# A change to a kernel

A Trainium2 kernel in raw Bass. Each change is traced through the code before it is run; then its result is given, and at the end why.

## The inputs

From the reference program:

~~~python
D_MODEL = 1024
BATCH = 1
SEQ = 256
DEPTH = 2
GRID_W = 64
CTX_LEN = 256
HEAD_DIM = 64
MIX_HEADS = D_MODEL // HEAD_DIM
A_Q_HEADS = MIX_HEADS // 2
A_KV_HEADS = A_Q_HEADS // 4
B_Q_HEADS = MIX_HEADS - A_Q_HEADS
B_KV_HEADS = B_Q_HEADS // 4
WINDOW = 128
BLOCK = 128
NA_ROWS = 8
NA_COLS = 16
NA_QCOLS = 16
NA_KCOLS = NA_QCOLS + NA_COLS
C_HEADS = D_MODEL // (2 * HEAD_DIM)
C_V_DIM = 2 * HEAD_DIM
D_FF = 4 * D_MODEL
ROPE_THETA = 10000.0
EPS = 1e-6
A_QW = A_Q_HEADS * HEAD_DIM
A_KVW = A_KV_HEADS * HEAD_DIM
B_QW = B_Q_HEADS * HEAD_DIM
B_KVW = B_KV_HEADS * HEAD_DIM
EVEN_WIDTHS = (A_QW, A_KVW, A_KVW, B_QW, B_KVW, B_KVW)
EVEN_IN = A_QW + 2 * A_KVW + B_QW + 2 * B_KVW
EVEN_OUT = A_QW + B_QW
C_QKW = C_HEADS * 2 * HEAD_DIM
C_VW = C_HEADS * C_V_DIM
ODD_IN = 2 * C_QKW + C_VW
A_HEADS = 6
A_NOPE = 64
A_ROPE = 32
A_V = 64
Q_LORA = 768
KV_LORA = 256
B_HEADS = 6
DILATED_PATTERNS = ((128, 1), (512, 4), (2048, 16))
C_HEADS_2 = 4
IDX_HEADS = 8
IDX_DIM = 64
def setup_inputs(seed=0):
    out = dict(first_inputs(seed))
    for name, value in second_inputs(seed + 1).items():
        if name != "x":
            out[name + "_2"] = value
    return out
def setup_inputs(seed=0):
    import zlib
    import numpy as np
    out = dict(_drawn_inputs(seed))
    spreads = {}
    factors = {'norm1_g': 5.11,
     'a_sink': 8.0,
     'b_rpb': 8.0,
     'lam_q1': 8.0,
     'lam_k1': 3.142,
     'lam_q2': 3.138,
     'subln_g': 6.192,
     'b_ada_2': 5.642,
     'q_norm_g_2': 8.0,
     'kv_norm_g_2': 8.0}
    for name, (base, spread) in spreads.items():
        noise = np.random.default_rng([zlib.crc32(name.encode()), seed]).standard_normal(out[name].shape)
        drawn = base * np.exp(spread * noise) if base else spread * noise
        out[name] = jnp.asarray(drawn.astype(out[name].dtype))
    for name, factor in factors.items():
        out[name] = (out[name] * factor).astype(out[name].dtype)
    return out
~~~

## The kernel

This version passes the check below. Parts that the changes do not touch are left out, as marked.

~~~python
import math
from contextlib import ExitStack
import concourse.bass as bass
import numpy as np
from concourse import mybir
F32 = mybir.dt.float32
F32R = mybir.dt.float32r
ALU = mybir.AluOpType
ACT = mybir.ActivationFunctionType
AX = mybir.AxisListType
P = 128
D = 1024
KT = D // P
N = 256
# ... lines 15 to 17 left out
ADA_N = 384
# ... lines 19 to 25 left out
C_ID, C_ONE, C_RQ, C_RM = 0, 128, 256, 384
C_COS, C_SIN, C_COSM, C_SINM = 512, 768, 1024, 1280
C_WIN, C_NBR, C_CAU = 1536, 2048, 2560
# ... lines 29 to 43 left out
B2_FM2 = 14
B2_UNITS = B2_FM1 + B2_FM2 + 6 + KT + 6 + 1 + 1 + KT
UNITS = U_B2 + 2 * B2_UNITS
ADA_UNITS = 12 * KT
def program(nc, wall, aall, const, prm, xin, rpb, ali, out):
    with ExitStack() as top:
        def sb(name, shape, dt=F32, scope=top):
            return scope.enter_context(nc.sbuf_tensor(name, shape, dt))
        sems = {}
        def sem(name):
            if name not in sems:
                sems[name] = top.enter_context(nc.semaphore(name))
            return sems[name]
        ps = top.enter_context(nc.psum_tensor("ps", [P, 8, 512], F32))
        X = sb("X", [P, KT, 2 * N])
        raw = sb("raw", [P, SLOTS, 1024])
        whi = sb("whi", [P, SLOTS, 1024], F32R)
# ... lines 61 to 67 stand in the diff
        SC = sb("SC", [P, 24, 8])
        small = sb("small", [P, 2, 16])
        lam = sb("lam", [P, 8])
        nsink = sb("nsink", [P, 8])
        mhalf = sb("mhalf", [P, 1])
        ident = cst[:, C_ID:C_ID + P]
        ones = cst[:, C_ONE:C_ONE + P]
        E = wk1[:, :, :].rearrange("p (g r) n -> p g r n", g=2)
        PT = wk2[:, :, :].rearrange("p (g r) n -> p g r n", g=2)
        SQ = wk1
        Y = wk2[:, 0:2, :]
        M = wk2[:, 2:4, :]
# ... lines 80 to 95 left out
        V1 = sb("V1", [P, 4, D], F32, s1)
        OY = sb("OY", [P, 8, N], F32, s1)
# ... lines 98 to 108 left out
        GT = sb("GT", [P, KT, N], F32, b2)
# ... lines 110 to 114 left out
        AL = sb("AL", [P, 10, 384], F32, b2)
        MO = sb("MO", [P, 2, P], F32, b2)
# ... lines 117 to 124 left out
        SB = sb("SB", [P, 4, 384], F32, sbx)
# ... lines 126 to 130 left out
        KOFF, KLEN = (0, P), (P, 2 * P)
# ... lines 132 to 148 left out
        norms = {}
# ... lines 150 to 155 left out
        norms["fin"] = Norm(xt, 8, 256, D, [(0, *mod(8, 2, 2, 0))], Gd, ready=[("mlp_added", 65)],
                            keep=(lambda k: X[:, k, 0:N], lambda k: par[:, P_FIN + k:P_FIN + k + 1], None))
        for l in range(2):
# ... lines 159 to 166 left out
            norms[f"ln{l}"] = Norm(xt, 8, 256, D, [(0, *mod(9, 2, 2, 24))] if l == 0 else [],
                                   Gd if l == 0 else None, eps=1e-5, ready=[("centred", 8 * (l + 1))],
                                   keep=(lambda k: X[:, k, 0:N],
# ... lines 170 to 173 left out
        for idx, name in enumerate(order):
# ... lines 175 to 206 left out
        p_a, p_b, V_B2, p_g, p_uq, p_uk, V_UV = [], [], [], [], [], [], []
# ... lines 208 to 228 left out
        for kind in range(2):
            for i in range(4):
                for t in range(4):
                    ctx_q = t >= 2
                    t2 = t % 2
                    bias = None
                    if not ctx_q:
                        bias = (two(cst[:, C_WIN + N * t2:C_WIN + N * t2 + N], N) if kind == 0
                                else BI[:, t2, 2 * i:2 * i + 2, :])
                    k0 = N if ctx_q else 0
                    jobs.append(Job(
# ... lines 240 to 243 left out
                        dst=(Hh[:, 4 * kind + i, P * t:P * t + P], Hl[:, 4 * kind + i, P * t:P * t + P]),
                        sink=(2 * i if kind == 0 else None)))
        J_L0 = (0, len(jobs))
        for h in range(8):
            for t in range(2):
                jobs.append(Job(
# ... lines 250 to 252 left out
                    dst=OY[:, h, P * t:P * t + P], diff=True))
        J_L1 = (J_L0[1], len(jobs))
        J_B2 = []
        for l in range(2):
            j0 = len(jobs)
            for i in range(3):
                for t in range(2):
                    jobs.append(Job(
                        q=[QA[0:96, 2 * i + r, P * t:P * t + P] for r in range(2)],
                        k=[KA[0:96, 2 * i + r, 0:KLEN[t]] for r in range(2)], nk=KLEN[t],
                        bias=two(cst[:, C_CAU + KOFF[t]:C_CAU + KOFF[t] + KLEN[t]], KLEN[t]),
                        pre=96 ** -0.5, post=1.0,
                        v=(lambda kt, r, i=i: VA[:, kt, 64 * (2 * i + r):64 * (2 * i + r) + 64]),
                        dst=(Gh[:, i, P * t:P * t + P], Gl[:, i, P * t:P * t + P]), gate=GT[:, i, P * t:P * t + P]))
            for i in range(3):
                for t in range(2):
                    jobs.append(Job(
                        q=[QK[rows(r), i, P * t:P * t + P] for r in range(2)],
                        k=[QK[rows(r), 3 + i, 0:KLEN[t]] for r in range(2)], nk=KLEN[t],
                        bias=AL[:, 2 * i:2 * i + 2, KOFF[t]:KOFF[t] + KLEN[t]], pre=0.125, post=1.0,
                        v=(lambda kt, r, i=i: V2[:, kt, 64 * (2 * i + r):64 * (2 * i + r) + 64]),
                        dst=(Gh[:, 3 + i, P * t:P * t + P], Gl[:, 3 + i, P * t:P * t + P]),
                        gate=GT[:, 3 + i, P * t:P * t + P]))
            for i in range(2):
                for t in range(2):
                    jobs.append(Job(
                        q=[QK[rows(r), 6 + i, P * t:P * t + P] for r in range(2)],
                        k=[QK[rows(r), 8 + i, 0:KLEN[t]] for r in range(2)], nk=KLEN[t],
                        bias=SB[:, 2 * i:2 * i + 2, KOFF[t]:KOFF[t] + KLEN[t]], pre=0.125, post=1.0,
                        v=(lambda kt, r, i=i: V2[:, kt, 384 + 64 * (2 * i + r):384 + 64 * (2 * i + r) + 64]),
                        dst=(Gh[:, 6 + i, P * t:P * t + P], Gl[:, 6 + i, P * t:P * t + P]),
# ... lines 284 to 293 left out
        def _(sp):
            def weight(u, slot):
                if not isinstance(u, int) or u >= SLOTS:
                    sp.wait_ge(sem("w_lo"), u - (SLOTS - 1))
                src = wall[u] if isinstance(u, int) else wall[bass.ds(u, 1), :, :].rearrange("a p n -> p (a n)")
                sp.dma_start(raw[:, slot, :], src).then_inc(sem(f"w_landed{slot}"), 16)
            def ada_unit(a, slot):
                if not isinstance(a, int) or a >= ADA_SLOTS:
                    sp.wait_ge(sem("a_used"), a - (ADA_SLOTS - 1))
                src = aall[a] if isinstance(a, int) else aall[bass.ds(a, 1), :, :].rearrange("a p n -> p (a n)")
                sp.dma_start(aring[:, slot, :], src).then_inc(sem(f"a_landed{slot}"), 16)
# ... lines 305 to 314 left out
            sp.dma_start(X[:, :, :], xin).then_inc(sem("x_landed"), 16)
# ... lines 316 to 337 left out
            sp.wait_ge(sem("modded"), norms["ln1"].t0 + 8)
            sp.dma_start(out, X[:, :, 0:N]).then_inc(sem("stored"), 16)
            sp.wait_ge(sem("stored"), 16)
        @block.scalar
        def _(act):
            def split_hi(u, slot, lap):
# ... lines 344 to 346 left out
                act.activation(whi[:, slot, :], raw[:, slot, :], ACT.Copy).then_inc(sem("w_hi"), 1)
            def ahead(u):
                if u + AHEAD < UNITS:
                    v = u + AHEAD
                    split_hi(v, v % SLOTS, v // SLOTS + 1)
            def ada_rows(g):
# ... lines 353 to 355 left out
                act.activation(AR[:, :], ps[:, 6, 0:ADA_N], ACT.Copy).then_inc(sem("ar_ready"), 1)
            def squares(n):
                for name, value in n.ready:
                    act.wait_ge(sem(name), value)
                for k in range(n.n):
                    t = n.t0 + k
                    if t >= 4:
                        act.wait_ge(sem("ss"), t - 3)
                    act.activation(SQ[:, t % 4, 0:n.T], n.src(k, n.T), ACT.Square).then_inc(sem("sq"), 1)
# ... lines 365 to 371 stand in the diff
                bank = ps[:, o % 4, :]
                if t.rope is None:
                    act.activation(t.dst, bank[:, 0:t.T], ACT.Copy).then_inc(sem("proj_out"), 1)
                    return
                r = pr.rope_index(i)
                n = 128 if t.rope == "q" else 96
                if r >= 2:
                    act.wait_ge(sem("rope_out"), r - 1)
                ins = act.activation(wk1[0:n, r % 2, 0:N], bank[0:n, 0:N], ACT.Copy)
                if t.rest is not None:
                    ins = act.activation(t.rest, bank[:, N:2 * N], ACT.Copy)
                ins.then_inc(sem("proj_out"), 1)
            def evac_v(u, o0, dsts):
                act.wait_ge(sem("w_used"), u + 1)
                for t, dst in enumerate(dsts):
                    act.activation(dst, ps[:, (o0 + t) % 4, 0:dst.shape[1]], ACT.Copy).then_inc(sem("proj_out"), 1)
            def attend(j0, j1):
                for s in range(j0, j1 + 3):
                    if j0 <= s - 2 < j1:
# ... lines 391 to 394 left out
                        act.activation(PT[:, g % 2, 0, 0:jobs[g].nk], ps[:, 4, 0:jobs[g].nk], ACT.Copy)\
                           .then_inc(sem("ev_a"), 1)
                    if s < j1:
# ... lines 398 to 402 left out
                        if j.sink is not None:
                            act.activation(st[:, 8:10], st[:, 8:10], ACT.Exp)
                        for r in range(2):
                            ins = act.activation(E[:, s % 2, r, 0:j.nk], ps[:, 2 * (s % 2) + r, 0:j.nk], ACT.Exp,
                                                 bias=st[:, 2 + r:3 + r], scale=j.post,
                                                 accum_out=st[:, 4 + r:5 + r])
                        ins.then_inc(sem("x_done"), 1)
                    if j0 <= s - 3 < j1:
                        g = s - 3
                        j = jobs[g]
                        if j.diff:
                            act.wait_ge(sem("pv_done"), g + 1)
                            act.activation(j.dst, ps[:, 6 + g % 2, 0:P], ACT.Copy).then_inc(sem("oy"), 1)
                        elif j.gate is None:
                            act.wait_ge(sem("pv_done"), g + 1)
                            act.activation(j.dst[0], ps[:, 6 + g % 2, 0:P], ACT.Copy).then_inc(sem("o_hi"), 1)
                        else:
                            act.wait_ge(sem("o_m"), GJOB[g] + 1)
                            act.activation(j.dst[0], MO[:, g % 2, :], ACT.Copy).then_inc(sem("o_hi"), 1)
            def mlp(u0, h0, T, g0):
                with act.Fori(0, QUARTERS) as it:
                    for j in range(16):
                        v = u0 + j + AHEAD
                        split_hi(16 * it + v, v % SLOTS, 4 * it + (v // SLOTS + 1))
                        if j < 8:
                            act.wait_ge(sem("w_used"), 16 * it + (u0 + j + 1))
                            act.wait_ge(sem("hid"), 8 * it + (h0 + j + 1))
                            act.activation(Y[:, j % 2, 0:T], ps[:, j % 2, 0:T], ACT.Relu).then_inc(sem("hid_r"), 1)
                            act.wait_ge(sem("hid_r"), 8 * it + (h0 + j + 1))
                            act.activation(HIDh[:, j, 0:T], Y[:, j % 2, 0:T], ACT.Square).then_inc(sem("hid_h"), 1)
                    ada_rows(1 * it + g0)
            act.wait_ge(sem("par_landed"), 16)
            act.activation(stp[:, 0, :, :], par[:, P_CV:P_CV + 24].rearrange("p (k v) -> p k v", v=3), ACT.Exp,
                           scale=-1.0).then_inc(sem("silu_e"), 1)
# ... lines 437 to 461 left out
            for i in range(L1_FM):
                ahead(U_L1 + i)
                evac(p_l1, i)
            for c in range(4):
                u = U_L1 + L1_FM + 2 * c
                ahead(u)
                ahead(u + 1)
# ... lines 469 to 471 left out
            for k in range(8):
                if k >= 4:
                    act.wait_ge(sem("sub_ss"), k - 3)
                act.activation(SQ[:, k % 4, 0:N], OY[:, k, :], ACT.Square).then_inc(sem("sub_sq"), 1)
            for k in range(8):
                act.wait_ge(sem("sub_y"), k + 1)
                act.activation(Hh[:, k, 0:N], OY[:, k, :], ACT.Copy).then_inc(sem("sub_hi"), 1)
            for i in range(KT):
                ahead(U_L1_OUT + i)
            squares(norms["l1b"])
            his(norms["l1b"])
            mlp(U_L1_MLP, 32, 256, 8)
            squares(norms["fin"])
            his(norms["fin"])
            for l in range(2):
                u0 = U_B2 + l * B2_UNITS
                for i in range(B2_FM1):
                    ahead(u0 + i)
                    evac(p_a[l], i)
                act.wait_ge(sem("rope_out"), p_a[l].r0 + 1)
                act.activation(KI[64:128, :], KK[0:64, :], ACT.Copy).then_inc(sem("ki_shift"), 1)
                squares(norms[f"q{l}"])
                squares(norms[f"kv{l}"])
                for i in range(4):
# ... lines 496 to 503 stand in the diff
                    u = u0 + 23 + 2 * c
                    ahead(u)
                    ahead(u + 1)
                    evac_v(u + 1, V_B2[l] + 2 * c, [V2[:, t, N * c:N * c + N] for t in range(2)])
                for i in range(KT):
                    u = u0 + 29 + i
                    ahead(u)
                    act.wait_ge(sem("w_used"), u + 1)
                    bank = ps[:, (p_g[l].o0 + i) % 4, 0:N]
                    act.activation(PQ[:, i, :], bank, ACT.Exp, scale=-1.0)
                    act.activation(GT[:, i, :], bank, ACT.Copy).then_inc(sem("proj_out"), 1)
                for i in range(6):
                    ahead(u0 + 37 + i)
                    evac(p_uq[l], i)
                ahead(u0 + 43)
                act.wait_ge(sem("w_used"), u0 + 44)
                for i in range(3):
                    bank = ps[:, (p_uk[l] + i) % 4, 0:N]
                    act.activation(KA[0:64, 2 * i, :], bank[0:64, :], ACT.Copy)
                    act.activation(KA[0:64, 2 * i + 1, :], bank[64:128, :], ACT.Copy).then_inc(sem("proj_out"), 1)
                ahead(u0 + 44)
                evac_v(u0 + 44, V_UV[l], [VA[:, t, :] for t in range(2)])
                act.wait_ge(sem("ix_ps"), l + 1)
                for b in range(4):
                    h = 4 * (b % 2) + b // 2
                    act.activation(RI[:, h:h + 3:2, P:3 * P], ps[:, b, :].rearrange("p (h n) -> p h n", h=2),
                                   ACT.Relu, scale=0.125)
                for b in range(2):
                    ins = act.activation(RI[:, b:b + 7:2, 0:P],
                                         ps[:, 4 + b, :].rearrange("p (h n) -> p h n", h=4), ACT.Relu, scale=0.125)
                ins.then_inc(sem("ri"), 1)
                attend(*J_B2[l])
                for i in range(KT):
                    ahead(u0 + 45 + i)
# ... lines 538 to 541 left out
        def _(dve):
            linked = [0]
            def link(ins):
                linked[0] += 1
                ins.then_inc(sem("dve_link"), 1)
                dve.wait_ge(sem("dve_link"), linked[0])
            def split_lo(u, slot):
                dve.wait_ge(sem("w_hi"), u + 1)
                dve.tensor_tensor(wlo[:, slot, :], raw[:, slot, :], whi[:, slot, :].bitcast(F32), ALU.subtract)\
                   .then_inc(sem("w_lo"), 1)
            def ahead(u):
                if u + AHEAD < UNITS:
                    split_lo(u + AHEAD, (u + AHEAD) % SLOTS)
            def ada_cols(g, s, gl, vecs):
                dve.wait_ge(sem("ada_tr"), g + 1)
                src = ps[:, 7, 0:ADA_N].rearrange("p (c j r) -> p r j c", c=3, j=4)
                for v in vecs:
                    if isinstance(gl, int):
                        dst = ada[:, s, v, 12 * gl:12 * gl + 12]
                        bias = par[:, P_AB + 48 * s + 12 * gl:P_AB + 48 * s + 12 * gl + 12]
                    else:
                        dst = ada[:, s, v, bass.ds(12 * gl, 12)]
                        bias = par[:, bass.ds(12 * gl + (P_AB + 48 * s), 12)]
                    ins = dve.tensor_tensor(dst.rearrange("p (j c) -> p j c", j=4), src[:, v, :, :],
                                            bias.rearrange("p (j c) -> p j c", j=4), ALU.add)
                ins.then_inc(sem("ada_ready"), 1)
            def scale_row(row, s, v, t0, gain):
                src = ada[:, s, v, t0:t0 + 8]
                if gain is None:
                    link(dve.tensor_scalar(SC[:, row, :], src, 1.0, None, ALU.add))
                else:
# ... lines 573 to 609 stand in the diff
                t = pr.tiles[i]
                r = pr.rope_index(i)
                n, c, s = (128, C_COS, C_SIN) if t.rope == "q" else (96, C_COSM, C_SINM)
# ... lines 613 to 615 left out
                link(dve.tensor_tensor(wk1[0:n, 2 + r % 2, 0:N], wk1[0:n, r % 2, 0:N], cst[0:n, c:c + N], ALU.mult))
                link(dve.tensor_tensor(wk1[0:n, r % 2, 0:N], ps[0:n, 4 + r % 2, 0:N], cst[0:n, s:s + N], ALU.mult))
                dve.tensor_tensor(t.dst, wk1[0:n, 2 + r % 2, 0:N], wk1[0:n, r % 2, 0:N], ALU.add)\
                   .then_inc(sem("rope_out"), 1)
            def steps(pr, lo, hi):
                for i in range(lo, hi):
                    ahead(pr.u0 + i)
                    if i and pr.tiles[i - 1].rope:
                        rope(pr, i - 1)
                if hi == len(pr.tiles) and pr.tiles[-1].rope:
                    rope(pr, hi - 1)
            def attend(j0, j1, side=None):
                for s in range(j0, j1 + 4):
                    if j0 <= s - 4 < j1:
                        g = s - 4
                        j = jobs[g]
                        if not j.diff:
                            dve.wait_ge(sem("o_hi"), HL[g])
                            src = MO[:, g % 2, :] if j.gate is not None else ps[:, 6 + g % 2, 0:P]
                            dve.tensor_tensor(j.dst[1], src, j.dst[0].bitcast(F32), ALU.subtract)\
# ... lines 636 to 665 left out
                    if j0 <= s - 1 < j1:
# ... lines 667 to 673 left out
                        if j.diff:
                            link(ins)
                            ins = dve.tensor_tensor(st[:, 7:8], st[:, 7:8], lam[:, 4:5], ALU.mult)
# ... lines 677 to 679 left out
                        if j.diff:
                            dve.wait_ge(sem("n_p"), g + 1)
                            ins = dve.scalar_tensor_tensor(e0, e0, st[:, 6:7], e1, ALU.mult, ALU.subtract)
# ... lines 683 to 716 left out
            def add_out(u0, o0, add):
                for i in range(KT):
                    ahead(u0 + i)
                    dve.wait_ge(sem("w_used"), u0 + i + 1)
                    add(i, ps[:, i % 4, :]).then_inc(sem("out_added"), 1)
            def gated(s, t0, T):
                def add(i, bank):
                    for v in range(T // N):
                        x = X[:, i, N * v:N * v + N]
                        ins = dve.scalar_tensor_tensor(x, bank[:, N * v:N * v + N], adacol(s, v, t0 + i), x,
# ... lines 727 to 729 left out
            def mlp(u0, h0, T, s, g0, s_next, vecs):
                with dve.Fori(0, QUARTERS) as it:
                    def lo(j):
                        dve.wait_ge(sem("hid_h"), 8 * it + (h0 + j + 1))
                        dve.tensor_tensor(HIDl[:, j, 0:T], M[:, j % 2, 0:T], HIDh[:, j, 0:T].bitcast(F32),
                                          ALU.subtract).then_inc(sem("hid"), 1)
                    for j in range(16):
                        v = u0 + j + AHEAD
                        split_lo(16 * it + v, v % SLOTS)
                        if j < 8:
                            dve.wait_ge(sem("hid_r"), 8 * it + (h0 + j + 1))
                            dve.wait_ge(sem("hid"), 8 * it + (h0 + j + 1))
                            dve.tensor_tensor(M[:, j % 2, 0:T], Y[:, j % 2, 0:T], Y[:, j % 2, 0:T], ALU.mult)\
                               .then_inc(sem("hid_a"), 1)
                            dve.wait_ge(sem("hid_a"), 8 * it + (h0 + j + 1))
                            lo(j)
                        else:
                            i = j - 8
                            dve.wait_ge(sem("w_used"), 16 * it + (u0 + j + 1))
                            gated(s, 40, T)(i, ps[:, 2 + i % 2, :]).then_inc(sem("mlp_added"), 1)
# ... lines 750 to 757 left out
            link(dve.tensor_scalar(stp[:, 1, :, :], stp[:, 0, :, :], 1.0, None, ALU.add))
            link(dve.reciprocal(stp[:, 0, :, :], stp[:, 1, :, :]))
            dve.tensor_tensor(scs[:, :, 0:3], par[:, P_CV:P_CV + 24].rearrange("p (k v) -> p k v", v=3),
                              stp[:, 0, :, :], ALU.mult).then_inc(sem("scs_ready"), 1)
            link(dve.tensor_scalar(nsink[:, :], par[:, P_SINK:P_SINK + 8], -1.0, None, ALU.mult))
            dve.tensor_tensor(lam[:, 0:2], par[:, P_LAM:P_LAM + 2], par[:, P_LAM + 2:P_LAM + 4], ALU.mult)\
               .then_inc(sem("lam_prod"), 1)
            link(dve.tensor_scalar(SC[:, 12, 0:1], par[:, P_SUB:P_SUB + 1], 1.0 - LAM_INIT, None, ALU.mult))
            for u in range(AHEAD):
                split_lo(u, u)
            dve.wait_ge(sem("lam_e"), 1)
# ... lines 769 to 774 stand in the diff
            scale_row(0, 0, 0, 8, P_N1)
            scale_row(1, 0, 1, 8, P_N1)
            modulate(norms["l0a"])
            steps(p_l0, 0, 8)
            ada_cols(2, 0, 2, (0, 1))
            steps(p_l0, 8, L0_FM)
            for h in range(2):
                ahead(U_L0 + L0_FM + h)
            ada_cols(3, 0, 3, (0, 1))
            dve.wait_ge(sem("rpb_done"), 1)
            attend(*J_L0)
            dve.wait_ge(sem("ada_ready"), 4)
            add_out(U_L0_OUT, 0, gated(0, 16, 512))
# ... lines 788 to 793 stand in the diff
            scale_row(4, 1, 0, 8, P_N1 + 8)
# ... lines 795 to 813 stand in the diff
                dve.tensor_tensor(Hl[:, k, 0:N], OY[:, k, :], Hh[:, k, 0:N].bitcast(F32), ALU.subtract)\
# ... lines 815 to 820 stand in the diff
            scale_row(8, 2, 2, 8, None)
            scale_row(9, 2, 2, 32, None)
# ... lines 823 to 839 stand in the diff
                    ahead(u0 + 29 + i)
                    dve.wait_ge(sem("proj_out"), p_g[l].o0 + i + 1)
                    link(dve.tensor_scalar(PQ[:, i, :], PQ[:, i, :], 1.0, None, ALU.add))
                    link(dve.reciprocal(PQ[:, i, :], PQ[:, i, :]))
                    dve.tensor_tensor(GT[:, i, :], GT[:, i, :], PQ[:, i, :], ALU.mult)
                steps(p_uq[l], 0, 6)
                ahead(u0 + 43)
                ahead(u0 + 44)
# ... lines 848 to 850 left out
                def add(i, bank, l=l):
                    x = X[:, i, 0:N]
                    link(dve.tensor_scalar(x, x, ALPHA, None, ALU.mult))
# ... lines 854 to 881 stand in the diff
                    pool.wait_ge(sem("rc_done"), g + 1)
# ... lines 883 to 890 stand in the diff
                pool.tensor_scalar(BI[:, t, :, :], BI[:, t, :, :], 8.0, None, ALU.mult).then_inc(sem("rpb_x8"), 1)
            pool.wait_ge(sem("rpb_x8"), 2)
            for t in range(2):
                ins = pool.tensor_tensor(BI[:, t, :, :], BI[:, t, :, :],
# ... lines 895 to 921 stand in the diff
                pe.matmul(o, a[0], b[0], start=first, stop=False)
                pe.matmul(o, a[0], b[1], start=False, stop=False)
                return pe.matmul(o, a[1], b[0], start=False, stop=last)
            def wtile(slot, c0, n):
                return whi[:, slot, c0:c0 + n], wlo[:, slot, c0:c0 + n]
# ... lines 927 to 934 left out
            def ada_turn(g):
                pe.wait_ge(sem("ar_ready"), g + 1)
                if not isinstance(g, int) or g:
                    pe.wait_ge(sem("ada_ready"), g)
                for c in range(3):
                    ins = pe.transpose(ps[:, 7, P * c:P * c + P], AR[:, P * c:P * c + P], ident)
# ... lines 941 to 952 stand in the diff
                    return
                r = pr.rope_index(i)
                n, c = (128, C_RQ) if t.rope == "q" else (96, C_RM)
# ... lines 956 to 960 left out
            def project(pr, lo, hi, x, kts=KT, ready=None, after=None):
                for i in range(lo, hi):
                    u, o, t = pr.u0 + i, pr.o0 + i, pr.tiles[i]
                    pe.wait_ge(sem("w_lo"), u + 1)
                    if o >= 4:
                        pe.wait_ge(sem("proj_out"), o - 3)
                    for k in range(kts):
                        if i == 0 and ready is not None:
                            pe.wait_ge(sem("nlo"), ready + k + 1)
                        ins = mm3(ps[:, o % 4, 0:t.T], wtile(u % SLOTS, P * k, P),
                                  (x[0](k)[:, 0:t.T], x[1](k)[:, 0:t.T]), k == 0, k == kts - 1)
                    ins.then_inc(sem("w_used"), 1)
                    if i:
                        rot(pr, i - 1)
                    if after:
                        after(i)
                if hi == len(pr.tiles):
                    rot(pr, hi - 1)
# ... lines 979 to 1043 left out
            def mlp(u0, h0, T, ready, a0, g0):
                for k in range(KT):
                    pe.wait_ge(sem("nlo"), ready + k + 1)
                with pe.Fori(0, QUARTERS) as it:
                    for j in range(16):
# ... lines 1049 to 1057 left out
                        for k in range(KT):
# ... lines 1059 to 1061 left out
                            ins = mm3(ps[:, 2 * (j // 8) + j % 2, 0:T], wtile((u0 + j) % SLOTS, P * k, P),
                                      (b[0][:, k, 0:T], b[1][:, k, 0:T]), k == 0, k == KT - 1)
# ... lines 1064 to 1069 left out
            Gx = (lambda k: Gh[:, k, :], lambda k: Gl[:, k, :])
# ... lines 1071 to 1075 left out
            pe.matmul(ps[:, 5, 0:2], ones, lam[:, 0:2], start=True, stop=True).then_inc(sem("lam_sum"), 1)
            sums(norms["l0a"])
            pe.wait_ge(sem("scs_ready"), 1)
            pe.wait_ge(sem("var"), 1)
            for a in range(2 * KT):
# ... lines 1081 to 1086 stand in the diff
                for a in range(2 * KT * i // 12, 2 * KT * (i + 1) // 12):
                    ada_static(2 * KT + a)
            project(p_l0, 0, L0_FM, Hx, ready=norms["l0a"].h0, after=ada_between)
# ... lines 1090 to 1092 left out
            pe.wait_ge(sem("rope_out"), 5)
            pe.wait_ge(sem("ada_ready"), 4)
            attend(*J_L0)
# ... lines 1096 to 1104 stand in the diff
            pe.wait_ge(sem("proj_out"), V_L1 + 16)
            pe.wait_ge(sem("rope_out"), p_l1.r0 + 16)
            attend(*J_L1)
            for k in range(8):
# ... lines 1109 to 1127 stand in the diff
                project(p_uq[l], 0, 6, Cx, kts=6, ready=norms[f"q{l}"].h0)
                pe.wait_ge(sem("nlo"), norms[f"kv{l}"].h0 + 2)
                u = u0 + 43
# ... lines 1131 to 1162 left out
                project_out(u0 + 45, 16 + 8 * l, 256, Gx)
                for k in range(KT):
                    pe.wait_ge(sem("out_added"), 16 + 8 * l + k + 1)
# ... lines 1166 to 1171 stand in the diff
    return np.concatenate([u, np.zeros((n // P, P, 1024 - k), w.dtype)], axis=2) if k < 1024 else u
def value_units(w):
    c = w.shape[1] // N
# ... lines 1175 to 1181 left out
    row = np.concatenate(parts, axis=1)
    return np.concatenate([row, np.zeros((P, 1024 - row.shape[1]), row.dtype)], axis=1)[None]
def cols(v):
    return v.reshape(-1, P).T
# ... lines 1186 to 1225 left out
    row, col = (t // 64).astype(np.float32), (t % 64).astype(np.float32)
# ... lines 1227 to 1238 left out
    for x, c0 in ((win, C_WIN), (nbr, C_NBR)):
# ... lines 1240 to 1290 left out
~~~

## The check

Each version is built for the chip and then run in the instruction-level simulator with its race detector on. The run must end, and the outputs must be finite and agree with the reference within bounds. A version can fail by a data race, a semaphore race, a deadlock, NaN or inf, wrong values, a read of memory that it has not written, or a refusal by the build. The simulator fills memory that was never written with NaN and refuses most reads of bytes that still belong to an earlier tile.

## Change 1, to the kernel above

~~~diff
--- before.py
+++ after.py
@@ -61,7 +61,9 @@
         wlo = sb("wlo", [P, SLOTS, 1024], F32R)
         wk1 = sb("wk1", [P, 4, 512])
         wk2 = sb("wk2", [P, 4, 512])
-        RS = sb("RS", [P, 2, 512])
+        RS = sb("RS", [P, 512])
+        VS = sb("VS", [P, 2, 16])
+        VR = sb("VR", [P, 2, 4])
         cst = sb("cst", [P, C_END])
         par = sb("par", [P, P_END])
         ada = sb("ada", [P, 3, 3, 48])
@@ -365,7 +367,14 @@
             def his(n):
                 for k in range(n.n):
                     act.wait_ge(sem("modded"), n.t0 + k + 1)
-                    act.activation(n.dst[0](k), M[:, (n.t0 + k) % 2, 0:n.T], ACT.Copy).then_inc(sem("nhi"), 1)
+                    for c0, _, shift in n.streams:
+                        c1 = min(c0 + N, n.T)
+                        o, m = n.dst[0](k)[:, c0:c1], M[:, (n.t0 + k) % 2, c0:c1]
+                        if n.keep or shift is None:
+                            ins = act.activation(o, m, ACT.Copy)
+                        else:
+                            ins = act.activation(o, m, ACT.Identity, bias=shift(k))
+                    ins.then_inc(sem("nhi"), 1)
             def evac(pr, i):
                 t, o = pr.tiles[i], pr.o0 + i
                 act.wait_ge(sem("w_used"), pr.u0 + i + 1)
@@ -496,8 +505,11 @@
                     ahead(u0 + 9 + i)
                     evac(p_b[l], i)
                 his(norms[f"q{l}"])
+                for i in range(4, 7):
+                    ahead(u0 + 9 + i)
+                    evac(p_b[l], i)
                 his(norms[f"kv{l}"])
-                for i in range(4, B2_FM2):
+                for i in range(7, B2_FM2):
                     ahead(u0 + 9 + i)
                     evac(p_b[l], i)
                 for c in range(3):
@@ -573,37 +585,53 @@
                     link(dve.scalar_tensor_tensor(SC[:, row, :], src, 1.0, par[:, gain:gain + 8], ALU.add, ALU.mult))
             def variance(n):
                 dve.wait_ge(sem("ss"), n.t0 + n.n)
-                if n.idx:
-                    dve.wait_ge(sem("rstd"), n.idx)
-                dve.tensor_scalar(RS[:, 0, 0:n.T], ps[:, 7, 0:n.T], 1.0 / n.width, n.eps, ALU.mult, ALU.add)\
+                for t in range(n.T // P):
+                    link(dve.tensor_tensor_reduce(RS[:, P * t:P * t + P], ps[:, 7, P * t:P * t + P], ident, 1.0, 0.0,
+                                                  ALU.mult, ALU.add, VR[:, 0, t:t + 1]))
+                dve.tensor_scalar(VR[:, 0, 0:n.T // P], VR[:, 0, 0:n.T // P], 1.0 / n.width, n.eps, ALU.mult, ALU.add)\
                    .then_inc(sem("var"), 1)
+            def diagonals(n):
+                dve.wait_ge(sem("rstd"), n.idx + 1)
+                for t in range(n.T // P):
+                    ins = dve.tensor_scalar(RS[:, P * t:P * t + P], ident, VR[:, 1, t:t + 1], None, ALU.mult)
+                ins.then_inc(sem("diag"), 1)
             def modulate(n):
+                root = ps[:, 7, :]
                 def lo(k):
                     dve.wait_ge(sem("nhi"), n.h0 + k + 1)
-                    dve.tensor_tensor(n.dst[1](k), M[:, (n.t0 + k) % 2, 0:n.T], n.dst[0](k).bitcast(F32),
-                                      ALU.subtract).then_inc(sem("nlo"), 1)
+                    m = M[:, (n.t0 + k) % 2, :]
+                    for c0, _, shift in n.streams:
+                        c1 = min(c0 + N, n.T)
+                        h, o = n.dst[0](k)[:, c0:c1].bitcast(F32), n.dst[1](k)[:, c0:c1]
+                        if n.keep or shift is None:
+                            ins = dve.tensor_tensor(o, m[:, c0:c1], h, ALU.subtract)
+                        else:
+                            ins = dve.scalar_tensor_tensor(o, m[:, c0:c1], shift(k), h, ALU.add, ALU.subtract)
+                    ins.then_inc(sem("nlo"), 1)
+                dve.wait_ge(sem("spread"), n.idx + 1)
                 for k in range(n.n):
                     t = n.t0 + k
-                    dve.wait_ge(sem("y"), t + 1)
                     if n.dst and n.h0 + k > 1:
                         dve.wait_ge(sem("nlo"), n.h0 + max(k - 1, 0))
-                    src = Y[:, t % 2, :]
+                    src = n.src(k, n.T)
                     if n.keep:
                         x, g, b = n.keep[0](k), n.keep[1](k), n.keep[2]
-                        ins = (dve.tensor_scalar(x, src[:, 0:n.T], g, None, ALU.mult) if b is None else
-                               dve.tensor_scalar(x, src[:, 0:n.T], g, b(k), ALU.mult, ALU.add))
-                        src = x
+                        ins = dve.scalar_tensor_tensor(x, src, g, root[:, 0:n.T], ALU.mult, ALU.mult)
+                        if b is not None:
+                            link(ins)
+                            ins = dve.tensor_scalar(x, x, b(k), None, ALU.add)
                         if n.streams:
                             link(ins)
-                    for c0, scale, shift in n.streams:
-                        c1 = min(c0 + N, n.T)
-                        a, m = src[:, c0:c1], M[:, t % 2, c0:c1]
-                        ins = (dve.tensor_scalar(m, a, scale(k), None, ALU.mult) if shift is None else
-                               dve.tensor_scalar(m, a, scale(k), shift(k), ALU.mult, ALU.add))
+                            ins = dve.tensor_scalar(M[:, t % 2, 0:n.T], x, n.streams[0][1](k), n.streams[0][2](k),
+                                                    ALU.mult, ALU.add)
+                    else:
+                        for c0, scale, _ in n.streams:
+                            c1 = min(c0 + N, n.T)
+                            ins = dve.scalar_tensor_tensor(M[:, t % 2, c0:c1], src[:, c0:c1], scale(k), root[:, c0:c1],
+                                                           ALU.mult, ALU.mult)
                     ins.then_inc(sem("modded"), 1)
-                    if n.dst:
-                        if k:
-                            lo(k - 1)
+                    if n.dst and k:
+                        lo(k - 1)
                 if n.dst:
                     lo(n.n - 1)
             def rope(pr, i):
@@ -769,6 +797,7 @@
             link(dve.tensor_tensor(lam[:, 4:5], lam[:, 2:3], lam[:, 3:4], ALU.subtract))
             link(dve.tensor_scalar(lam[:, 4:5], lam[:, 4:5], LAM_INIT, None, ALU.add))
             variance(norms["l0a"])
+            diagonals(norms["l0a"])
             for g in range(2):
                 ada_cols(g, 0, g, (0, 1))
             dve.wait_ge(sem("ada_ready"), 2)
@@ -788,6 +817,7 @@
             scale_row(2, 0, 0, 32, P_N2)
             scale_row(3, 0, 1, 32, P_N2)
             variance(norms["l0b"])
+            diagonals(norms["l0b"])
             modulate(norms["l0b"])
             mlp(U_L0_MLP, 0, 512, 0, 4, 1, (0, 1))
             dve.wait_ge(sem("ada_ready"), 8)
@@ -795,19 +825,29 @@
             scale_row(5, 1, 1, 8, P_N1 + 8)
             scale_row(6, 1, 0, 32, P_N2 + 8)
             variance(norms["l1a"])
+            diagonals(norms["l1a"])
             modulate(norms["l1a"])
             steps(p_l1, 0, L1_FM)
             for v in range(8):
                 ahead(U_L1 + L1_FM + v)
             attend(*J_L1)
+            for k in range(8):
+                dve.wait_ge(sem("sub_ss"), k + 1)
+                for t in range(2):
+                    c = N * (k % 2) + P * t
+                    link(dve.tensor_tensor_reduce(RS[:, P * t:P * t + P], ps[:, k // 2, c:c + P], ident, 1.0, 0.0,
+                                                  ALU.mult, ALU.add, VS[:, 0, 2 * k + t:2 * k + t + 1]))
+            dve.tensor_scalar(VS[:, 0, :], VS[:, 0, :], 1.0 / P, 1e-6, ALU.mult, ALU.add).then_inc(sem("sub_var"), 1)
+            dve.wait_ge(sem("sub_rs"), 1)
             for b in range(4):
-                dve.wait_ge(sem("sub_ss"), 2 * b + 2)
-                dve.tensor_scalar(wk2[:, b, :], ps[:, b, :], 1.0 / P, 1e-6, ALU.mult, ALU.add)\
-                   .then_inc(sem("sub_var"), 1)
+                for c in range(4):
+                    ins = dve.tensor_scalar(wk2[:, b, P * c:P * c + P], ident, VS[:, 1, 4 * b + c:4 * b + c + 1], None,
+                                            ALU.mult)
+                ins.then_inc(sem("sub_diag"), 1)
             for k in range(8):
-                dve.wait_ge(sem("sub_rs"), k // 2 + 1)
+                dve.wait_ge(sem("sub_spread"), k // 2 + 1)
                 dve.scalar_tensor_tensor(OY[:, k, :], OY[:, k, :], SC[:, 12, 0:1],
-                                         wk2[:, k // 2, N * (k % 2):N * (k % 2) + N], ALU.mult, ALU.mult)\
+                                         ps[:, k // 2, N * (k % 2):N * (k % 2) + N], ALU.mult, ALU.mult)\
                    .then_inc(sem("sub_y"), 1)
             for k in range(8):
                 dve.wait_ge(sem("sub_hi"), k + 1)
@@ -815,6 +855,7 @@
                    .then_inc(sem("sub_lo"), 1)
             add_out(U_L1_OUT, 8, gated(1, 16, 256))
             variance(norms["l1b"])
+            diagonals(norms["l1b"])
             modulate(norms["l1b"])
             mlp(U_L1_MLP, 32, 256, 1, 8, 2, (2,))
             dve.wait_ge(sem("ada_ready"), 12)
@@ -823,17 +864,22 @@
             scale_row(10, 2, 2, 16, None)
             scale_row(11, 2, 2, 40, None)
             variance(norms["fin"])
+            diagonals(norms["fin"])
             modulate(norms["fin"])
             for l in range(2):
                 u0 = U_B2 + l * B2_UNITS
                 steps(p_a[l], 0, B2_FM1)
                 steps(p_b[l], 0, 2)
                 variance(norms[f"q{l}"])
+                diagonals(norms[f"q{l}"])
                 steps(p_b[l], 2, 4)
                 modulate(norms[f"q{l}"])
+                steps(p_b[l], 4, 5)
                 variance(norms[f"kv{l}"])
+                diagonals(norms[f"kv{l}"])
+                steps(p_b[l], 5, 7)
                 modulate(norms[f"kv{l}"])
-                steps(p_b[l], 4, B2_FM2)
+                steps(p_b[l], 7, B2_FM2)
                 for v in range(6):
                     ahead(u0 + 23 + v)
                 for i in range(KT):
@@ -854,28 +900,20 @@
                     return dve.scalar_tensor_tensor(x, bank[:, 0:N], SC[:, 10 + l, i:i + 1], x, ALU.mult, ALU.add)
                 add_out(u0 + 45, 16 + 8 * l, add)
                 dve.wait_ge(sem("mean_sum"), l + 1)
-                link(dve.tensor_scalar(RS[:, 0, 0:N], ps[:, 7, 0:N], 1.0 / D, None, ALU.mult))
+                link(dve.tensor_scalar(RS[:, 0:N], ps[:, 7, 0:N], 1.0 / D, None, ALU.mult))
                 for k in range(KT):
-                    dve.tensor_tensor(X[:, k, 0:N], X[:, k, 0:N], RS[:, 0, 0:N], ALU.subtract)\
+                    dve.tensor_tensor(X[:, k, 0:N], X[:, k, 0:N], RS[:, 0:N], ALU.subtract)\
                        .then_inc(sem("centred"), 1)
                 variance(norms[f"ln{l}"])
+                diagonals(norms[f"ln{l}"])
                 modulate(norms[f"ln{l}"])
         @block.gpsimd
         def _(pool):
             def root(dst, src, T):
                 return pool.tensor_tensor(dst, src, mhalf[:, 0:1].to_broadcast([P, T]), ALU.pow)
-            def normalise(n):
+            def roots(n):
                 pool.wait_ge(sem("var"), n.idx + 1)
-                if n.idx:
-                    pool.wait_ge(sem("y"), n.t0)
-                root(RS[:, 1, 0:n.T], RS[:, 0, 0:n.T], n.T).then_inc(sem("rstd"), 1)
-                pool.wait_ge(sem("rstd"), n.idx + 1)
-                for k in range(n.n):
-                    t = n.t0 + k
-                    if t >= 2:
-                        pool.wait_ge(sem("modded"), t - 1)
-                    pool.tensor_tensor(Y[:, t % 2, 0:n.T], n.src(k, n.T), RS[:, 1, 0:n.T], ALU.mult)\
-                        .then_inc(sem("y"), 1)
+                root(VR[:, 1, 0:n.T // P], VR[:, 0, 0:n.T // P], n.T // P).then_inc(sem("rstd"), 1)
             def attend(j0, j1):
                 for g in range(j0, j1):
                     j = jobs[g]
@@ -883,8 +921,7 @@
                     e = E[:, g % 2, 1, 0:j.nk]
                     pool.tensor_scalar(e, e, small[:, g % 2, 7:8], None, ALU.mult).then_inc(sem("n_p"), 1)
             pool.wait_ge(sem("mhalf_set"), 1)
-            pool.wait_ge(sem("x_landed"), 16)
-            normalise(norms["l0a"])
+            roots(norms["l0a"])
             pool.wait_ge(sem("rpb_landed"), 16 * 4)
             pool.wait_ge(sem("cst_landed"), 16)
             for t in range(2):
@@ -895,27 +932,26 @@
                                          cst[:, None, C_NBR + N * t:C_NBR + N * t + N].to_broadcast([P, 8, N]), ALU.add)
             ins.then_inc(sem("rpb_done"), 1)
             attend(*J_L0)
-            normalise(norms["l0b"])
-            normalise(norms["l1a"])
+            roots(norms["l0b"])
+            roots(norms["l1a"])
             attend(*J_L1)
-            for b in range(4):
-                pool.wait_ge(sem("sub_var"), b + 1)
-                root(wk2[:, b, :], wk2[:, b, :], 512).then_inc(sem("sub_rs"), 1)
-            normalise(norms["l1b"])
-            normalise(norms["fin"])
+            pool.wait_ge(sem("sub_var"), 1)
+            root(VS[:, 1, :], VS[:, 0, :], 16).then_inc(sem("sub_rs"), 1)
+            roots(norms["l1b"])
+            roots(norms["fin"])
             for l in range(2):
                 pool.wait_ge(sem("rope_out"), p_a[l].r0 + 1)
                 pool.tensor_copy(KA[64:96, :, :], KK[64:96, None, :].to_broadcast([32, 6, N])).then_inc(sem("kr_done"), 1)
                 pool.wait_ge(sem("kr_done"), l + 1)
-                normalise(norms[f"q{l}"])
-                normalise(norms[f"kv{l}"])
+                roots(norms[f"q{l}"])
+                roots(norms[f"kv{l}"])
                 j0, j1 = J_B2[l]
                 attend(j0, j0 + 10)
                 pool.wait_ge(sem("sel_done"), l + 1)
                 pool.tensor_tensor(SB[:, :, :], AL[:, 6:10, :], SEL[:, None, :].to_broadcast([P, 4, 384]), ALU.add)\
                     .then_inc(sem("sb_done"), 1)
                 attend(j0 + 10, j1)
-                normalise(norms[f"ln{l}"])
+                roots(norms[f"ln{l}"])
         @block.tensor
         def _(pe):
             def mm3(o, a, b, first, last):
@@ -941,12 +977,15 @@
                 ins.then_inc(sem("ada_tr"), 1)
             def sums(n):
                 if n.idx:
-                    pe.wait_ge(sem("var"), n.idx)
+                    pe.wait_ge(sem("modded"), n.t0)
                 for k in range(n.n):
                     t = n.t0 + k
                     pe.wait_ge(sem("sq"), t + 1)
                     pe.matmul(ps[:, 7, 0:n.T], ones, SQ[:, t % 4, 0:n.T], start=(k == 0), stop=(k == n.n - 1))\
                       .then_inc(sem("ss"), 1)
+            def spread(n):
+                pe.wait_ge(sem("diag"), n.idx + 1)
+                pe.matmul(ps[:, 7, 0:n.T], ones, RS[:, 0:n.T], start=True, stop=True).then_inc(sem("spread"), 1)
             def rot(pr, i):
                 t = pr.tiles[i]
                 if t.rope is None:
@@ -1081,6 +1120,8 @@
                 ada_static(a)
                 if a % KT == KT - 1:
                     ada_turn(a // KT)
+            pe.wait_ge(sem("ada_ready"), 2)
+            spread(norms["l0a"])
             def ada_between(i):
                 if i == 6:
                     ada_turn(2)
@@ -1096,9 +1137,11 @@
             pe.wait_ge(sem("o_lo"), HL[J_L0[1] - 1])
             project_out(U_L0_OUT, 0, 512, Hx)
             sums(norms["l0b"])
+            spread(norms["l0b"])
             mlp(U_L0_MLP, 0, 512, norms["l0b"].h0, 4 * KT, 4)
             pe.wait_ge(sem("ada_ready"), 8)
             sums(norms["l1a"])
+            spread(norms["l1a"])
             project(p_l1, 0, L1_FM, Hx, ready=norms["l1a"].h0)
             for c in range(4):
                 values(U_L1 + L1_FM + 2 * c, V_L1 + 4 * c, 4, Hx)
@@ -1109,19 +1152,29 @@
                 pe.wait_ge(sem("sub_sq"), k + 1)
                 pe.matmul(ps[:, k // 2, N * (k % 2):N * (k % 2) + N], ones, SQ[:, k % 4, 0:N], start=True, stop=True)\
                   .then_inc(sem("sub_ss"), 1)
+            for b in range(4):
+                pe.wait_ge(sem("sub_diag"), b + 1)
+                pe.matmul(ps[:, b, :], ones, wk2[:, b, :], start=True, stop=True).then_inc(sem("sub_spread"), 1)
             pe.wait_ge(sem("sub_lo"), 8)
             project_out(U_L1_OUT, 8, 256, Hx)
             sums(norms["l1b"])
+            spread(norms["l1b"])
             mlp(U_L1_MLP, 32, 256, norms["l1b"].h0, 8 * KT, 8)
             pe.wait_ge(sem("ada_ready"), 12)
             sums(norms["fin"])
+            spread(norms["fin"])
             for l in range(2):
                 u0 = U_B2 + l * B2_UNITS
                 project(p_a[l], 0, B2_FM1, Gx, ready=norms["fin" if l == 0 else "ln0"].h0)
                 project(p_b[l], 0, 2, Gx)
                 sums(norms[f"q{l}"])
+                project(p_b[l], 2, 4, Gx)
+                spread(norms[f"q{l}"])
+                project(p_b[l], 4, 5, Gx)
                 sums(norms[f"kv{l}"])
-                project(p_b[l], 2, B2_FM2, Gx)
+                project(p_b[l], 5, 7, Gx)
+                spread(norms[f"kv{l}"])
+                project(p_b[l], 7, B2_FM2, Gx)
                 for c in range(3):
                     values(u0 + 23 + 2 * c, V_B2[l] + 2 * c, 2, Gx)
                 project(p_g[l], 0, KT, Gx)
@@ -1166,6 +1219,7 @@
                     ins = pe.matmul(ps[:, 7, 0:N], ones, X[:, k, 0:N], start=(k == 0), stop=(k == KT - 1))
                 ins.then_inc(sem("mean_sum"), 1)
                 sums(norms[f"ln{l}"])
+                spread(norms[f"ln{l}"])
 def feature_units(w):
     k, n = w.shape
     u = w.reshape(k // P, P, n // P, P).transpose(2, 1, 0, 3).reshape(n // P, P, k)
~~~

### Trace

1. The diff, hunk by hunk.
- RS becomes [P,512]; VS [P,2,16] and VR [P,2,4] are added.
- `his` works per stream and adds the shift as an Identity bias.
- ACT evacuates p_b tiles 4 to 6 before `his(kv)`.
- `variance` takes diagonals of bank 7 into VR; `diagonals` writes RS from `ident`; `modulate` reads its root from bank 7 after `spread`.
- DVE calls to `diagonals` are added; p_b steps are regrouped 2-4, 4-5, 5-7, 7-14.
- The sub-norm reads banks 0-3 per `sub_ss` k+1, fills VS, writes diagonals into wk2, and reads banks 0-3 again.
- The RS mean loses an index.
- Pool: `normalise` becomes `roots`; its `x_landed` wait, Y writes and `y` go.
- PE: `sums` waits `modded`, `spread` is added, projections are regrouped, and `sub_spread` matmuls write banks 0-3.

2. Is the diagonal arithmetic right? `sums` multiplies by ones, so bank 7 holds the token sum in every row. Multiplying columns P*t..P*t+P by `ident` and adding along the row gives VR[p,0,t] = sum of token 128t+p. With T=512, t runs 0..3; with 256, 0..1. `spread` computes ones.T @ RS, where RS holds diag(rstd), so each column n of every row is rstd[n]. The values agree with the old RS[:,1].

3. Are VR and RS written before they are read, and safely reused? The reduces are each linked, then VR[:,0] is scaled and `var` raised; Pool waits `var` idx+1 and writes VR[:,1]; DVE waits `rstd` idx+1. The next variance writes RS only after `modulate` waited `sem("spread"), n.idx + 1`, so PE has finished its RS read. The mean write into RS also follows `modulate(kv)`. The next root write to VR[:,1] follows diag, spread and a later `var`. `ident` lies in cst; PE used `ones` of that tensor before raising `ss`, which DVE waits for. Ordered.

4. Does anything write bank 7 while it holds the root? For l0a, PE waits `var` 1, runs ada turns 0 and 1 into bank 7, waits `ada_ready` 2, then spreads. `ada_turn(2)` comes at i==6 of project, whose i==0 waits nlo for all eight k; lo(7) follows all modded reads. For l0b, `sums` waits modded 8, and PE has waited `ada_ready` 4. The mlp waits all nlo before its ada turns; l1a and fin wait ada_ready 8 and 12. For kv, modded q.t0+6 is waited. Attention's bank 7 use comes after the corresponding nlo waits. All closed.

5. Are M and the shift handled properly? M[t%2] at k=2 waits nlo h0+1, meaning lo(0) done, which itself waited nhi. k=0 and k=1 wait nlo h0, all earlier norms. The shift columns are DVE-written before `ada_ready`, DVE waits that, and modded carries the order to ACT. hi = round(m+shift) and lo = (m+shift)-hi reproduce the earlier split. With keep, M already holds the shift and `his` copies. The new scalar_tensor_tensor has one PSUM tensor input, which the Trainium skill's PSUM page permits (two would read zeros).

6. Can the B2 reordering deadlock? ACT squares for kv wait at most ss q.t0+4, and `sums(q)` supplies q.t0+6. PE project 2-4 needs evacuations of tiles two and one before p_b 0. Spread(q) needs diag, after steps 0-2. `his(q)` waits modded, which DVE gives after spread. Project 4-5 then sums(kv) need modded only; ACT evacuates 4 to 6 from project 5-7, after which `his(kv)` meets `modulate(kv)`. DVE `ahead(6)` needs w_hi from ACT after evac(5), which project 5-7 supplies. No cycle. Which p_b tiles carry rope, and so use wk1 while SQ of kv is pending, is in left-out lines.

7. The sub-norm, with numbers. PE writes `ps[:, k // 2, N * (k % 2):...]` then raises `sub_ss`: k=0 fills bank 0 columns 0-255, k=1 fills bank 0 columns 256-511. PE waits only `sub_sq` k+1; ACT's squares wait `sub_ss` only from k=4, so k=1's square needs nothing from DVE. Before, DVE waited `2 * b + 2`, both halves. Now for k=0 it waits `sub_ss` 1 and starts two reduces on bank 0, columns 0-127 and 128-255. Does a line hold PE's k=1 matmul off? None: nothing DVE raises there is awaited by PE before `sub_diag`, after the whole loop. So DVE reads bank 0 while PE may write bank 0, all 128 partitions. The same holds for k=2 with k=3 in bank 1, and k=6 with k=7 in bank 3. The columns are disjoint, but the Trainium skill's PSUM page states that TensorE writing and VectorE reading one bank and quadrant at once collide, even at disjoint columns, with wrong reads, so guards go by bank.

8. Does timing keep them apart? ACT's next square takes a few hundred ns and PE's 256-column fp32 matmul is of like length, while DVE does two linked reduces in that time. Overlap is to be expected, and no semaphore excludes it.

9. The rest of that block. VS reduces are linked, Pool waits `sub_var` 1, DVE waits `sub_rs` 1. Rows 0 and 2 of wk2 were last PT, read by PE before `sub_ss`. Spread into bank b waits `sub_diag` b+1, after all reduces; DVE reads bank k//2 after `sub_spread` k//2+1, when that bank is whole. project_out waits `sub_lo` 8. These hold.

10. Weighing. Values, slots and waits elsewhere trace clean. The one fault is the removed pairing wait: bank 0's first half is read while its second half is written, unordered. Forecast: a PSUM bank conflict reported as a data race, in the layer-1 sub-norm. The remaining doubt is whether the detector judges by bank or by bytes.

Verdict before the run: it fails with a data race (chance of passing: 27 in 100).

### Result

The version failed with a data race.

~~~text
PsumBankConflict: PSUM bank conflict (core 0): DVE READ(ps) and the earlier PE WRITE(ps) both use PSUM bank 0, partitions 0-31, and nothing orders them: the earlier instruction is PE instruction #3771 and engine DVE is only synchronized with PE instructions through #3770.
Prior Instruction I-9719 :  PE Matmult wait:S[sub_sq]>=2 out=[dt.float32@ps_set+256:[[4096, 128], [1, 256]]] in=[dt.float32@wk1_set+512:[[2048, 128], [1, 256]], dt.float32@cst_set+128:[[2944, 128], [1, 128]]] start_tensor_calc=True stop_tensor_calc=True tile_size=(128, 128) tile_position=(0, 0)  update:S[sub_ss]++1
Current Instruction I-4497 : DVE TENSOR_TENSOR_REDUCE wait:S[sub_ss]>=1 out=[dt.float32@RS_set:[[512, 128], [1, 128]], dt.float32@VS_set:[[32, 128], [1, 1]]] in=[dt.float32@ps_set:[[4096, 128], [1, 128]], dt.float32@cst_set:[[2944, 128], [1, 128]], 0, 1] isa_opcode=174 verify=True op_name=TENSOR_TENSOR_REDUCE rd1_en=True subdim=0 shape=CustomDveShape.TTSS imm2=0.0 row=1 perf_max=0 stateful=False 
~~~

## Trying a fix

Step 7 found this fault. PE #3771, waiting `sub_sq` 2, is the k=1 matmul writing bank 0 from column 256; the DVE reduce waits only `sub_ss` 1, so it is ordered through #3770, the k=0 matmul. The reduces must wait for both halves, as the old `2 * b + 2` did.

~~~diff
--- before.py
+++ after.py
@@ -833,5 +833,5 @@
             attend(*J_L1)
             for k in range(8):
-                dve.wait_ge(sem("sub_ss"), k + 1)
+                dve.wait_ge(sem("sub_ss"), 2 * (k // 2) + 2)
                 for t in range(2):
                     c = N * (k % 2) + P * t
~~~

For k=0 and 1 the wait is 2, for k=6 and 7 it is 8, so each bank's two matmuls are finished before its first read, and later matmuls go to other banks. PE raises all eight `sub_ss` without any DVE signal from this loop, so no deadlock arises. The doubt is a later fault that this stop hid: the regrouped projections with rope buffers in left-out lines, the sharing of wk1, or precision. Chance of passing: 72 in 100.

The patched version passed the check.

The run confirms the wait and shows no second fault; it was not run on a chip. The patch cures the fault with no more order than needed: the banks stay separate, so reads of bank 0 may still overlap matmuls into later banks. It gives up only the overlap of a bank's first reduces with its own second matmul. The same line covers all four banks; the printed code shows no other place to mend.

## Why change 1 failed

The deciding rule is in the Trainium skill's PSUM page: two engines on one bank and quadrant must be ordered, even at disjoint columns. By that page a chip that overlaps them raises `PSUM_COLLISION`, and the reader mostly gets wrong data. Before the change, the wait for `2 * b + 2` kept DVE out of each bank until both of its matmuls had completed.

The trace in hindsight. The forecast was right, and step 7 decided it. Its further pairs, banks 1 and 3, were not reported as such; the same lines give them. Step 8's timing, "a few hundred ns", was a guess and was not needed, since the message rests on missing order. Step 10's doubt, "whether the detector judges by bank or by bytes", is settled for two engines in PSUM: it judges by bank and quadrant.

Step 6 left rope tiles to left-out lines. The patched version, which differs in that wait alone, settles its reordering for the simulator. Step 6 is loose where it says that project 4-5 and `sums(kv)` "need modded only": `project` waits `w_lo` and `proj_out`, not `modded`, and `sums` also waits `sq`. Tile 4 is also evacuated after project 4-5, not 5-7.

To carry over. When a change splits a per-bank PSUM wait into finer waits, check that every TensorE write to that bank and quadrant is still ordered, before or after, against each access that VectorE or ScalarE makes there, whatever columns the two use. Here the k=1 write was ordered neither way, while the later `sub_spread` write to the same bank is ordered after the reads by `sub_diag`.
